# A change to a kernel

A Trainium2 kernel in raw Bass. Each change is traced through the code before it is run; then its result is given, and at the end why.

## The inputs

From the reference program:

~~~python
D_MODEL = 1024
BATCH = 1
SEQ = 512
DEPTH = 2
CONF_WIDTH = 512
CONF_KERNEL = 31
SC_WIDTH = 512
SC_KERNEL = 3
MLA_HEADS = 8
QK_NOPE = 64
QK_ROPE = 32
V_HEAD = 64
Q_LORA = 384
KV_LORA = 256
MLA_WIDTH = MLA_HEADS * V_HEAD
ROPE_THETA = 10000.0
Q_BLOCK = 128
N_BRANCH = 3
LN_EPS = 1e-5
RMS_EPS = 1e-6
DEEPNORM_ALPHA = (2 * DEPTH) ** 0.25
DEEPNORM_BETA = (8 * DEPTH) ** -0.25
ADA_SCALE = 0.5
IN_SIZES = (2 * CONF_WIDTH, CONF_WIDTH, 3 * SC_WIDTH, SC_WIDTH, Q_LORA, KV_LORA, QK_ROPE, MLA_WIDTH, N_BRANCH * D_MODEL)
D_IN = 2 * CONF_WIDTH + CONF_WIDTH + 3 * SC_WIDTH + SC_WIDTH + Q_LORA + KV_LORA + QK_ROPE + MLA_WIDTH + N_BRANCH * D_MODEL
CTX_LEN = 256
GRID_W = 64
N_MIXERS = 2
EXPAND = 2
D_INNER = EXPAND * D_MODEL
MLSTM_HEADS = 4
MLSTM_HEAD_DIM = D_INNER // MLSTM_HEADS
CHUNK = 64
CONV_K = 3
FOURIER_GROUPS = 8
FOURIER_GROUP_DIM = D_INNER // FOURIER_GROUPS
N_MLSTM_LAYERS = (DEPTH + 1) // 2
N_FOURIER_LAYERS = DEPTH // 2
EPS = 1e-6
H = MLSTM_HEADS
def setup_inputs(seed=0):
    out = dict(first_inputs(seed))
    for name, value in second_inputs(seed + 1).items():
        if name != "x":
            out[name + "_2"] = value
    return out
def setup_inputs(seed=0):
    import zlib
    import numpy as np
    out = dict(_drawn_inputs(seed))
    spreads = {}
    factors = {'b_ada': 8.0,
     'conv_a_w': 2.808,
     'conv_a_b': 8.0,
     'ln_a_g': 8.0,
     'ln_a_b': 8.0,
     'q_norm_g': 8.0,
     'kv_norm_g': 8.0,
     'w_uq': 8.0,
     'w_ukv': 4.372,
     'w_c_out': 4.558,
     'm_conv_b_2': 3.446,
     'm_b_i_2': 8.0}
    for name, (base, spread) in spreads.items():
        noise = np.random.default_rng([zlib.crc32(name.encode()), seed]).standard_normal(out[name].shape)
        drawn = base * np.exp(spread * noise) if base else spread * noise
        out[name] = __import__('jax').numpy.asarray(drawn.astype(out[name].dtype))
    for name, factor in factors.items():
        out[name] = (out[name] * factor).astype(out[name].dtype)
    return out
~~~

## The kernel

This version passes the check below. Parts that the changes do not touch are left out, as marked.

~~~python
from contextlib import ExitStack
import numpy as np
import concourse.bass as bass
from concourse import mybir
F32 = mybir.dt.float32
F32R = mybir.dt.float32r
I32 = mybir.dt.int32
ACT = mybir.ActivationFunctionType
ALU = mybir.AluOpType
AX = mybir.AxisListType.X
D = 1024
KT = D // 128
S = 512
L1 = 2
# ... lines 15 to 23 left out
CTX = 256
SEQ = CTX + S
# ... lines 26 to 28 left out
MH = 4
DH = E2 // MH
NC = DH // 128
FG = 8
FD = E2 // FG
# ... lines 34 to 36 left out
RING = 3
U_TMP = (0, 1, 3)
ADA_PARTS = 3 * D // S
PER_LAYER = 87
# ... lines 41 to 44 left out
NBLOCKS = BASE_F + 32 + 16
# ... lines 46 to 50 left out
for _l in range(L1):
# ... lines 52 to 64 left out
class Count:
# ... lines 66 to 73 left out
    def also(self, *label):
        assert label not in self.at, label
        self.at[label] = self.n
    def when(self, *label):
        return self.known[label] if self.known is not None else 1
def program(nc, io, known):
    ctx = ExitStack()
    with ctx:
# ... lines 82 to 88 left out
        KB = 1024
# ... lines 90 to 135 left out
        banks = [ctx.enter_context(nc.psum_tensor(f"bank{i}", [128, 512], F32)) for i in range(8)]
        x_park = nc.dram_tensor("x_park", [KT, 128, S], F32, kind="Internal").ap()
        pe_done, act_done, dve_done = sem("pe_done"), sem("act_done"), sem("dve_done")
# ... lines 139 to 149 left out
        kH, kL = at(124 * KB, [128, NC, SEQ], F32R), at(136 * KB, [128, NC, SEQ], F32R)
        qH, qL = at(148 * KB, [128, NC, S], F32R), at(156 * KB, [128, NC, S], F32R)
        qcH, qcL = at(164 * KB, [128, CTX], F32R), at(165 * KB, [128, CTX], F32R)
        xm_f = [at((166 + 3 * i) * KB, [128, SEQ]) for i in range(2)]
# ... lines 154 to 193 left out
        xm_park = nc.dram_tensor("xm_park", [MH, NC, 128, SEQ], F32, kind="Internal").ap()
        xc_park = nc.dram_tensor("xc_park", [MH, NC, 128, S], F32, kind="Internal").ap()
        s_park = nc.dram_tensor("s_park", [MH, 4, 128, SEQ], F32, kind="Internal").ap()
        ctx_landed, dft_landed, mask_landed = sem("ctx_landed"), sem("dft_landed"), sem("mask_landed")
        xm_parked, xc_parked = ([sem(f"{n}_parked{i}") for i in range(2)] for n in ("xm", "xc"))
        s_parked, xc_low = sem("s_parked"), sem("xc_low")
        xm_back, xc_back, s_back = sem("xm_back"), sem("xc_back"), sem("s_back")
        A_ORDER = [("x", 0, 0), ("gates", 0), ("x", 0, 1), ("x", 0, 2), ("x", 0, 3)]
        for h in range(MH):
            A_ORDER += [("x", h + 1, 0)] if h + 1 < MH else []
            A_ORDER += [("q", h, 0), ("q", h, 1), ("k", h, 0), ("k", h, 1)]
            A_ORDER += [("gates", h + 1)] + [("x", h + 1, c) for c in (1, 2, 3)] if h + 1 < MH else []
        AB = {key: BASE_A + i for i, key in enumerate(A_ORDER)}
        def B_Z(h): return BASE_B + PER_HEAD_B * h
        def B_W(h): return BASE_B + PER_HEAD_B * h + 8
        def B_FU(g): return BASE_F + (4 * g - 2 if g else 0)
# ... lines 210 to 215 stand in the diff
        cp, ca, cd = (Count(known and known[i]) for i in range(3))
        p, a, d = cp.mark, ca.mark, cd.mark
        P, A, Dn = cp.when, ca.when, cd.when
        def V(name, l=0, j=0, n=1):
# ... lines 220 to 239 left out
        def _(sp):
# ... lines 241 to 260 left out
            for l in range(L1):
                groups = ADA_PARTS // 2 - (l == L1 - 1)
                with sp.Fori(0, groups) as i:
                    load_two_groups(i, l)
                if l == L1 - 1:
                    load_two_groups(groups, l, ahead=0)
                last = PER_LAYER if l == 0 else NBLOCKS - PER_LAYER - RING
                with sp.Fori(24, last // RING) as i:
# ... lines 269 to 271 left out
        def _(pool):
# ... lines 273 to 279 left out
            for b in range(BASE_A, BASE_B):
                low_part(b, b % RING)
                for h in range(MH):
# ... lines 283 to 291 left out
        def _(act):
            split = [0]
            def split_to(n):
                while split[0] < min(n, NBLOCKS):
# ... lines 296 to 299 left out
                    act.activation(w_hi[b % RING][:], w_raw[b % RING][:], ACT.Copy).then_inc(weights_hi, 1)
# ... lines 301 to 315 left out
            def layer_out(l, j):
                act.wait_ge(dve_done, Dn(l, "x_norm", j))
                act.activation(x[:, j, :], x[:, j, :], ACT.Identity, bias=V("ln_b", l, j), scale=V("ln_g", l, j))\
                    .then_inc(act_done, a(l, "y", j))
            def u_high(l, j):
# ... lines 321 to 323 left out
                act.activation(uH[:, j, :], tmp[U_TMP[j % 3]][:], ACT.Copy).then_inc(act_done, a(l, "uH", j))
            def norm_squares(tiles, js, cols, label, tmp=tmp, ready=None):
                for j in js:
                    if ready:
                        act.wait_ge(*ready(j))
                    if j >= 2:
                        act.wait_ge(pe_done, P(*label, "sq", j - 2))
                    act.activation(tmp[j % 2][:, 0:cols], tiles[:, j, :], ACT.Square).then_inc(act_done, a(*label, "sq", j))
# ... lines 332 to 338 left out
            for l in range(L1):
                for j in range(KT):
                    if l:
                        layer_out(l - 1, j)
# ... lines 343 to 351 left out
                def evac(dst, bank, label, step, func=ACT.Copy, **kw):
# ... lines 353 to 356 left out
                def square(dst, src, label, j, free):
                    if free is not None:
                        act.wait_ge(pe_done, P(*free))
                    act.wait_ge(act_done, A(l, label, j))
                    act.activation(dst, src, ACT.Square).then_inc(act_done, a(l, label + "_sq", j))
# ... lines 362 to 371 left out
                for j in range(3):
                    act.wait_ge(dve_done, Dn(l, "qn", j))
                    act.activation(qnH[:, j, :], q_lat[:, j, :], ACT.Copy).then_inc(act_done, a(l, "qnH", j))
# ... lines 375 to 378 left out
                for j in range(2):
                    act.wait_ge(dve_done, Dn(l, "kn", j))
                    act.activation(knH[:, j, :], kv_lat[:, j, :], ACT.Copy).then_inc(act_done, a(l, "knH", j))
# ... lines 382 to 400 left out
                def probs_unit():
# ... lines 402 to 407 left out
                    act.activation(prob_t[:, u % 2, 0:n], banks[5][:, 0:n], ACT.Copy).then_inc(act_done, a(l, "probs_t", u))
# ... lines 409 to 430 left out
                for j in range(NA):
                    for k, name in enumerate(("xb", "gc", "gb", "bg")):
                        def mid(j=j, k=k, name=name):
                            act.wait_ge(pe_done, P(l, name, j))
                            if name == "xb":
                                if j:
                                    act.wait_ge(dve_done, Dn(l, "bc", j - 1))
                                act.activation(tmp[2][:], banks[k % 2][:], ACT.Copy).then_inc(act_done, a(l, "xb", j))
# ... lines 439 to 447 left out
                    act.activation(bH[:, j, :], tmp[1][:], ACT.Copy).then_inc(act_done, a(l, "bH", j))
# ... lines 449 to 458 left out
                for j in range(NA):
# ... lines 460 to 469 left out
                    act.activation(cH[:, j, :], tmp[1][:], ACT.Copy, scale=0.5).then_inc(act_done, a(l, "cH", j))
                def merge_gate(j, k):
                    q, c = divmod(j, 2)
# ... lines 473 to 500 left out
                for j in range(NA):
                    act.wait_ge(dve_done, Dn(l, "a_out", j))
                    act.activation(aH[:, j, :], a_acc[:, j, :], ACT.Copy, scale=0.25).then_inc(act_done, a(l, "aH", j))
                    if j:
                        merge_gate(1, j - 1)
                for q in range(4):
# ... lines 507 to 510 left out
                    for c in range(2):
# ... lines 512 to 516 left out
                        act.activation(mH[:, j, :], sig[3 * c][:], ACT.Copy, scale=0.5).then_inc(act_done, a(l, "mH", j))
                for j in range(KT):
# ... lines 519 to 523 left out
                    act.activation(tmp[j % 2][:], banks[j % 2][:], ACT.Copy, scale=ada[:, l, 2 * KT + j:2 * KT + j + 1])\
                        .then_inc(act_done, a(l, "wo", j))
                    split_to(B_O(l) + j + 1 + RING)
                    if j == 0:
# ... lines 528 to 530 left out
                        for i in range(KT):
                            src = io["x"][i] if l == 0 else x_park[i]
                            act.dma_start(x_old[:, i, :], src).then_inc(x_back, 16)
                    if l < L1 - 1:
# ... lines 535 to 541 left out
                    if 1 <= j <= 3:
                        norm_squares(ctx_x, range(3 * j - 3, min(3 * j, KT)), CTX, ("nc",), ctx_tmp)
# ... lines 544 to 546 left out
                        norm_high(cH2, i, CTX, ada[:, 3, i:i + 1], ("nc",), ctx_tmp)
                for j in range(KT):
                    act.wait_ge(dve_done, Dn(l, "x_cent", j))
                    if j >= 2:
                        act.wait_ge(pe_done, P(l, "x_sq", j - 2))
# ... lines 552 to 560 stand in the diff
            xms = [0]
            def xm_evac(h, c):
                n = xms[0]
                b = xm_f[c % 2]
                act.wait_ge(pe_done, P("xm", h, c))
                if h and c == 1:
                    act.wait_ge(s_parked, 64 * h)
                if n >= 2:
                    act.wait_ge(xm_parked[c % 2], 16 * (n // 2))
                    act.wait_ge(dve_done, Dn("xmL", *divmod(n - 2, NC)))
                act.activation(b[:, CTX:], banks[c % 2][:], ACT.Copy).then_inc(act_done, a("xm_l", h, c))
                act.activation(b[:, 0:CTX], banks[2 + c % 2][:, 0:CTX], ACT.Copy).then_inc(act_done, a("xm", h, c))
                act.wait_ge(act_done, A("xm", h, c))
                act.dma_start(xm_park[h, c], b[:]).then_inc(xm_parked[c % 2], 16)
                split_to(AB["x", h, c] + 1 + RING)
                if n:
# ... lines 577 to 605 stand in the diff
                    if h or e:
                        act.wait_ge(pe_done, P("gate_q", *divmod(NC * h + e - 1, NC)))
                        act.wait_ge(dve_done, Dn("qcL", *divmod(NC * h + e - 1, NC)))
# ... lines 609 to 614 stand in the diff
                    act.activation(kH[:, e, 0:CTX], banks[2 + e % 2][:, 0:CTX], ACT.Copy, scale=DH ** -0.5).then_inc(act_done, a("kcH", h, e))
                    if e % 2:
                        split_to(AB["k", h, e // 2] + 1 + RING)
                for i in range(4):
                    act.wait_ge(pe_done, P("scores", h, i))
                    if i:
                        act.wait_ge(s_parked, 16 * (4 * h + i))
# ... lines 622 to 638 stand in the diff
                act.activation(g_z[32:40, lo:hi], bank[96:104, 0:hi - lo], ACT.Copy).then_inc(act_done, a("g_low", lo))
            act.wait_ge(dve_done, Dn("g_abs"))
            act.activation(g_e[0:8, :], g_e[0:8, :], ACT.Exp).then_inc(act_done, a("g_exp"))
            act.wait_ge(act_done, A("g_exp"))
            act.activation(g_e[0:8, :], g_e[0:8, :], ACT.Ln, bias=ones[0:8, 0:1]).then_inc(act_done, a("g_ln"))
# ... lines 644 to 651 left out
            for i in range(2):
                act.wait_ge(xm_parked[i], 8 * NC * MH)
                act.wait_ge(xc_parked[i], 8 * NC * MH)
            act.wait_ge(s_parked, 64 * MH)
# ... lines 656 to 659 left out
            for h in range(MH):
# ... lines 661 to 664 left out
                for k in range(2):
                    act.wait_ge(pe_done, P("g_row", h, k))
                    act.activation(g_row[:, k, CTX:], banks[4 + k][:], ACT.Copy).then_inc(act_done, a())
                    act.activation(g_row[:, k, 0:CTX], banks[2 + k][:, 0:CTX], ACT.Copy).then_inc(act_done, a("g_row", h, k))
                def weights_dir(i):
# ... lines 670 to 679 left out
                    ca.also("w_dir", h, i)
                def values(tiles):
                    for t in tiles:
# ... lines 683 to 685 left out
                        act.activation(vH[:, t, :], banks[V_BANK[t]][:], ACT.Copy).then_inc(act_done, a("vH", h, t))
                def o_tanh(i):
                    act.wait_ge(pe_done, P("o", h, i))
                    act.wait_ge(dve_done, Dn("ya", *divmod(NC * h + i - 1, NC)) if h or i else Dn("m_cols"))
# ... lines 690 to 695 left out
                def turned(i):
                    act.wait_ge(pe_done, P("p_t", h, i))
                    if h or i:
                        act.wait_ge(pe_done, P("pv", *divmod(4 * h + i - 1, 4)))
                    act.activation(ptH[:, 0:CTX], banks[2][:, 0:CTX], ACT.Copy).then_inc(act_done, a())
                    act.activation(ptH[:, CTX:], banks[3][:], ACT.Copy).then_inc(act_done, a("ptH", h, i))
                def y_high(c):
# ... lines 703 to 705 left out
                    act.activation(yH[:, c, :], t2[2 + c % 2][:], ACT.Copy, scale=0.25).then_inc(act_done, a("yH", h, c))
# ... lines 707 to 724 left out
                if h + 1 < MH:
# ... lines 726 to 732 left out
                if h + 1 < MH:
# ... lines 734 to 738 left out
            norm_squares(x, range(KT), S, ("n1",), ready=lambda j: (dve_done, Dn("x2", MH - 1, j)))
# ... lines 740 to 745 left out
            act.activation(dft1H[:].rearrange("p k c -> p (k c)"), d_raw[:, 0:512], ACT.Copy).then_inc(act_done, a())
            act.activation(dft2H[:].rearrange("p k c -> p (k c)"), d_raw[:, 512:], ACT.Copy).then_inc(act_done, a("dftH"))
            def fu_evac(g):
                for c in range(2):
# ... lines 750 to 752 left out
                    act.activation(f_uH[:, c, :], banks[c][:], ACT.Copy).then_inc(act_done, a("f_uH", g, c))
                    split_to(B_FU(g) + c + 1 + RING)
            def fy_evac(g):
                for t in range(4):
# ... lines 757 to 759 left out
                    act.activation(f_yH[:, t, :], banks[F_BANK[t % 3]][:, 0:256], ACT.Copy).then_inc(act_done, a("f_yH", g, t))
            def fz_evac(g):
# ... lines 762 to 764 left out
                act.activation(f_b[:], banks[5][:, 0:HP], ACT.Copy, scale=V("not_first")).then_inc(act_done, a("f_b", g))
# ... lines 766 to 771 left out
                for c in range(2):
                    act.wait_ge(dve_done, Dn("fy", g, c))
                    act.activation(fyH[:, 2 * g + c, :], f_s[c][:], ACT.Copy, scale=0.5).then_inc(act_done, a("fyH", g, c))
# ... lines 775 to 785 left out
            norm_squares(x, range(KT), S, ("nf",), (f_s[0], f_s[1], f_rstd), ready=lambda j: (dve_done, Dn("x3", j)))
# ... lines 787 to 792 left out
        def _(dve):
            def wd(*label):
                dve.wait_ge(dve_done, Dn(*label) if label else cd.n)
            def wa(*label):
                dve.wait_ge(act_done, A(*label))
            def wp(*label):
                dve.wait_ge(pe_done, P(*label))
            def low(dst, src, hi, *label):
                dve.tensor_tensor(dst, src, hi.bitcast(F32), ALU.subtract).then_inc(dve_done, d(*label))
            def twice_sigmoid_times(dst, tanh, by, *label):
                dve.scalar_tensor_tensor(dst, tanh, 1.0, by, ALU.add, ALU.mult).then_inc(dve_done, d(*label))
            def low_of(scale, dst, src, hi, *label):
                dve.scalar_tensor_tensor(dst, src, scale, hi.bitcast(F32), ALU.mult, ALU.subtract).then_inc(dve_done, d(*label))
# ... lines 806 to 839 left out
            def first_ada_part(part):
# ... lines 841 to 846 left out
                for k in range(KT):
                    src, c = ada_first[4 * part + k // 2][:, k % 2, :], c_act[:, k, 0:1]
                    if k == 0:
                        dve.tensor_scalar(acc[:], src, c, None, ALU.mult).then_inc(dve_done, d())
                    else:
                        wd()
                        dve.scalar_tensor_tensor(acc[:], src, c, acc[:], ALU.mult, ALU.add).then_inc(dve_done, d())
                cd.also("ada_first", part)
            def ada_out(row, bias, first, n, at=0):
                dve.tensor_tensor(ada[:, row, first:first + n], banks[7][:, at + first:at + first + n],
                                  V("b_ada", bias, first, n), ALU.add).then_inc(dve_done, d())
            made = [0]
            def products(block):
                l, at = divmod(block, PER_LAYER)
                while made[0] < 16 * ADA_PARTS * (l + 1):
# ... lines 862 to 867 left out
                    acc, src, c = ada_acc[g % 2][which], ada_raw[k % 2], c_act[:, tile, col:col + 1]
                    dve.wait_ge(ada_landed[k % 2], 16 * (k // 2 + 1))
                    if tile == 0:
                        dve.wait_ge(ada_taken, 4 + 6 * l + g - 1)
                        dve.tensor_scalar(acc[:], src[:], c, None, ALU.mult).then_inc(ada_sums, 1)
                    else:
                        dve.wait_ge(ada_sums, made[0] - (l and 1))
                        dve.scalar_tensor_tensor(acc[:], src[:], c, acc[:], ALU.mult, ALU.add).then_inc(ada_sums, 1)
# ... lines 876 to 906 left out
            for l in range(L1):
# ... lines 908 to 975 left out
                unit, conv = [0], [0]
# ... lines 977 to 1005 left out
                def conv_a(n):
                    while n and conv[0] < conv_ready[0] * TAPS_A:
                        j, k = conv[0] // TAPS_A, conv[0] % TAPS_A
                        src = a_pad[:, j, k:k + S]
                        if k == 0:
                            wd()
                            dve.tensor_scalar(a_acc[:, j, :], src, V("conv_a_w", l, j * TAPS_A), V("conv_a_b", l, j),
                                              ALU.mult, ALU.add).then_inc(dve_done, d(l, "tap", j, 0))
                        else:
                            wd(l, "tap", j, k - 1)
                            dve.scalar_tensor_tensor(a_acc[:, j, :], src, V("conv_a_w", l, j * TAPS_A + k), a_acc[:, j, :],
                                                     ALU.mult, ALU.add).then_inc(dve_done, d(l, "tap", j, k))
                        conv[0] += 1
# ... lines 1019 to 1042 left out
                for j in range(NA):
# ... lines 1044 to 1071 left out
                    def mid(j=j):
# ... lines 1073 to 1076 left out
                        cd.also(l, "bsilu", j)
# ... lines 1078 to 1089 left out
                assert conv[0] == NA * TAPS_A
                for j in range(NA):
# ... lines 1092 to 1096 left out
                    cd.also(l, "csilu", j)
# ... lines 1098 to 1139 left out
                for which, (bias, _, row) in enumerate(ADA_PAIR[l]):
                    ada_out(row, bias, 0, 3 * KT, 3 * KT * which)
                cd.also("ada_out", l)
                dve.wait_ge(x_back, 16 * KT * (l + 1))
                for j in range(KT):
# ... lines 1145 to 1147 left out
                    if l == L1 - 1 and j == 5:
# ... lines 1149 to 1151 left out
                    if l == L1 - 1 and j == 6:
# ... lines 1153 to 1161 left out
            for j in range(KT):
                x_norm(L1 - 1, j)
            norm_scales(2, 0)
            norm_recip(S, ("n0",))
            norm_parts(x, uH, uL, range(KT), S, lambda j: ada[:, 2, j:j + 1], ("n0",))
            wd()
            dve.memset(grid_pad[:], 0.0).then_inc(dve_done, d())
            dve.memset(line_pad[:], 0.0).then_inc(dve_done, d())
            dve.memset(gate_w[:].bitcast(F32), 0.0).then_inc(dve_done, d("frames"))
# ... lines 1171 to 1196 stand in the diff
            def spread_gates(h):
                b = AB["gates", h]
                dve.wait_ge(weights_lo, b + 1)
                if h:
                    wp("gate_k", h - 1, NC - 1)
                wd()
                for n, src in enumerate((w_hi[b % RING], w_lo[b % RING])):
                    v = src[:, 0:12 * 16].bitcast(F32).rearrange("p (t g) -> p t g", g=16)
                    for k in range(2):
                        o = 64 * n + 32 * k
                        dve.tensor_copy(gate_w[:, :, o:o + 8], v[:, :, 8 * k:8 * k + 8]).then_inc(dve_done, d())
                cd.also("gate_w", h)
# ... lines 1209 to 1241 stand in the diff
                                         ALU.add, ALU.add).then_inc(dve_done, d())
                dve.scalar_tensor_tensor(g_z[0:8, lo:hi], bank[32:40, 0:hi - lo], V("m_b_f")[32:40, :], g_z[32:40, lo:hi],
                                         ALU.add, ALU.add).then_inc(dve_done, d())
            wd()
# ... lines 1246 to 1254 left out
            for k in range(2):
                for op, src, dst in ((ALU.add, g_lf, g_F[k]), (ALU.max, None, g_M[k])):
                    if op is ALU.max:
                        wd()
                        G = g_G if k == 0 else g_Mb
                        dve.tensor_tensor(G[0:8, :], g_in[0:8, :], g_F[k][0:8, :], ALU.subtract).then_inc(dve_done, d())
                        src = G
                        wd()
                    last = 0.0
                    for s_v, o_v, one in zip(spans(k, src), spans(k, dst), (g_one[0:8, 0:CTX], g_one[0:8, CTX:])):
                        dve.tensor_tensor_scan(o_v, one, s_v, last, ALU.mult, op).then_inc(dve_done, d())
                        wd()
                        last = dst[0:8, CTX - 1:CTX] if k == 0 else dst[0:8, 0:1]
# ... lines 1268 to 1276 left out
            def diag(h, i):
# ... lines 1278 to 1280 left out
                for k, m in enumerate((mask, mask_b)):
                    dve.tensor_tensor(w_dir[:, k, d0:d0 + 128], g_row[:, k, d0:d0 + 128], m[:], ALU.add).then_inc(dve_done, d())
                cd.also("w_diag", h, i)
            def weigh(h, i):
# ... lines 1285 to 1288 left out
                for n, (k, lo, hi) in enumerate(((0, 0, d1), (1, 0, CTX), (1, d0, SEQ))):
# ... lines 1290 to 1302 left out
                if h or i:
                    wp("p_t", *divmod(4 * h + i - 1, 4))
# ... lines 1305 to 1311 left out
                cd.also("p_sum", h, i)
            for h in range(MH):
# ... lines 1314 to 1443 left out
        def _(pe):
            def product(out, wh, wl, xh, xl, start, stop):
                pe.matmul(out, wh, xh, start=start, stop=False)
                pe.matmul(out, wh, xl, start=False, stop=False)
                return pe.matmul(out, wl, xh, start=False, stop=stop)
# ... lines 1449 to 1466 left out
            def first_chunks(out, b, labels, ready):
                for k in range(KT):
                    pe.wait_ge(dve_done, ready(k))
# ... lines 1470 to 1505 left out
            for l in range(L1):
# ... lines 1507 to 1621 left out
                for j in range(NA):
                    for k, name in enumerate(("xb", "gc", "gb", "bg")):
# ... lines 1624 to 1650 left out
                def merge(jj, k):
                    n = 3 * jj + k
                    b = B_Y(l) + 9 * (jj // 2) + 3 * (jj % 2) + k
                    pe.wait_ge(*((act_done, A(l, "mg", *divmod(n - 2, 3))) if n >= 2 else (dve_done, Dn(l, "csilu_", 2 + n))))
# ... lines 1655 to 1661 left out
                cp.also(l, "a_mean")
# ... lines 1663 to 1669 left out
                for q in range(4):
# ... lines 1671 to 1674 left out
                    for c in range(2):
                        jj = 2 * q + c
                        for k in range(3):
# ... lines 1678 to 1684 left out
                            if n >= 5:
                                pe.wait_ge(dve_done, Dn(l, "gy", *divmod(n - 5, 3)))
# ... lines 1687 to 1691 left out
                for j in range(KT):
# ... lines 1693 to 1695 left out
                    if l == L1 - 1 and 2 <= j <= 4:
# ... lines 1697 to 1702 left out
                cp.also(l, "x_mean")
# ... lines 1704 to 1706 left out
            norm_sums(range(KT), S, ("n0",))
            def pair(b, slots, lat, con, bank, label, free, end):
                for f in free:
                    pe.wait_ge(*f)
                pe.wait_ge(weights_lo, b + 1)
                for n, s in enumerate(slots):
                    wh, wl = w_at(b, s)
                    first, last = n == 0, n == len(slots) - 1
                    product(banks[bank][:], wh, wl, *lat(n), first, last)
                    mm = product(banks[2 + bank][:, 0:CTX], wh, wl, *con(n), first, last)
                mm.then_inc(pe_done, p(*label))
                if end:
                    cp.also("block", b)
            def gate(kt, lat, con, label, free):
                for f in free:
                    pe.wait_ge(*f)
                first, last = gates_n[0] == 0, gates_n[0] == 3 * NC * MH - 1
                w = gate_w[:, kt, :]
                for n in range(2):
                    pe.matmul(banks[7][:], w, lat[n], start=(first and n == 0), stop=(last and n == 1))
                    mm = pe.matmul(banks[6][:, 0:CTX], w, con[n], start=(first and n == 0), stop=(last and n == 1))
# ... lines 1728 to 1731 left out
            def xm(h, c):
                n = xs[0]
                free = []
                if n >= 2:
                    free = [(act_done, A("xm", *divmod(n - 2, NC)))]
                if h and c < 2:
                    free = [(dve_done, Dn("kL", h - 1, 2 + c, 1)) if c else (act_done, A("xm", h - 1, 2))]
# ... lines 1739 to 1745 stand in the diff
                xs[0] += 1
            def gate_x(h, c):
                free = [(dve_done, Dn("xmL", h, c))]
                if c == 0:
                    free.append((dve_done, Dn("gate_w", h)))
                gate(GV + c, (xmH[:, CTX:], xmL[:, CTX:]), (xmH[:, 0:CTX], xmL[:, 0:CTX]), ("gate_x", h, c), free)
                if c == 0:
                    cp.also("block", AB["gates", h])
            def gate_q(h, e):
                gate(GQ + e, (qH[:, e, :], qL[:, e, :]), (qcH[:], qcL[:]), ("gate_q", h, e), [(dve_done, Dn("qcL", h, e))])
            def gate_k(h, e):
                gate(GK + e, (kH[:, e, CTX:], kL[:, e, CTX:]), (kH[:, e, 0:CTX], kL[:, e, 0:CTX]), ("gate_k", h, e),
                     [(dve_done, Dn("kL", h, e, 1))])
            def projected(name, h, e, free):
                xcl = lambda k: (xcH[:, k, CTX:], xcL[:, k, CTX:])
                xcc = lambda k: (xcH[:, k, 0:CTX], xcL[:, k, 0:CTX])
                pair(AB[name, h, e // 2], [4 * (e % 2) + k for k in range(NC)], xcl, xcc, e % 2, (name, h, e), free, e % 2 == 1)
            for k in range(KT):
                pe.wait_ge(dve_done, Dn("n0", "uL", k))
                for c in range(2):
                    if k == 0:
                        pe.wait_ge(weights_lo, AB["x", 0, c] + 1)
                    product(banks[c][:], *w_at(AB["x", 0, c], k), uH[:, k, :], uL[:, k, :], k == 0, k == KT - 1)
            pe.wait_ge(dve_done, Dn("nc", "uL", KT - 1))
            for c in range(2):
                for k in range(KT):
                    mm = product(banks[2 + c][:, 0:CTX], *w_at(AB["x", 0, c], k), cH2[:, k, :], cL2[:, k, :], k == 0, k == KT - 1)
                mm.then_inc(pe_done, p("xm", 0, c))
                cp.also("block", AB["x", 0, c])
                xs[0] += 1
            gate_x(0, 0)
            for c in (2, 3):
                xm(0, c)
                gate_x(0, c - 1)
            for h in range(MH):
                if h + 1 < MH:
                    xm(h + 1, 0)
                gate_x(h, NC - 1)
                b = AB["q", h, 0]
                pe.wait_ge(act_done, A("xm", h + 1, 0) if h + 1 < MH else A("xm", h, 2))
                for k in range(NC):
                    pe.wait_ge(xc_low, NC * h + k + 1)
                    for e in range(2):
                        if k == e == 0:
                            pe.wait_ge(weights_lo, b + 1)
                        if k == 0 and e:
                            pe.wait_ge(act_done, A("xm", h, 3))
                        w = w_at(b, 4 * e + k)
                        product(banks[e][:], *w, xcH[:, k, CTX:], xcL[:, k, CTX:], k == 0, k == NC - 1)
                        mm = product(banks[2 + e][:, 0:CTX], *w, xcH[:, k, 0:CTX], xcL[:, k, 0:CTX], k == 0, k == NC - 1)
                        if k == NC - 1:
                            mm.then_inc(pe_done, p("q", h, e))
                cp.also("block", b)
# ... lines 1799 to 1802 left out
                for e in range(NC):
                    projected("k", h, e, [(dve_done, Dn("kL", h, e - 2, 1) if e >= 2 else Dn("qcL", h, 2 + e))])
                    if e == 0:
                        gate_q(h, NC - 1)
                    else:
# ... lines 1808 to 1819 stand in the diff
                    for c in (1, 2, 3):
                        xm(h + 1, c)
                        if c > 1:
                            gate_x(h + 1, c - 1)
            cp.also("gates")
            def o_chunk(h, i):
                if h or i:
                    pe.wait_ge(*((act_done, A("o", h, i - 1)) if i else (dve_done, Dn("x2", h - 1, 4))))
                else:
                    pe.wait_ge(dve_done, Dn("kL", MH - 1, 3, 1))
                u_chunk(banks[0], B_Z(h) + 2 * i, ("o", h, i))
            def z_chunk(h, i):
                if h or i:
                    pe.wait_ge(dve_done, Dn("z_gate", h, i - 1) if i else Dn("x2", h - 1, 5))
                u_chunk(banks[1], B_Z(h) + 2 * i + 1, ("z", h, i))
            o_chunk(0, 0)
            pe.wait_ge(dve_done, Dn("g_G"))
            for i in range(4):
                for k, rows in enumerate(g_M + g_m):
# ... lines 1839 to 1841 left out
            for h in range(MH):
                def values(tiles):
                    for t in tiles:
                        if t >= 4:
                            pe.wait_ge(dve_done, Dn("vL", h, t - 4))
                        elif t >= 2:
                            pe.wait_ge(act_done, A("g_row", h, 1))
                        elif h:
# ... lines 1850 to 1860 left out
                def weighted_values(i):
                    pe.wait_ge(dve_done, Dn("ptL", h, i))
                    pe.wait_ge(dve_done, Dn("h_c", h, i - 2) if i >= 2 else Dn("vL", h, 5))
                    for t in range(6):
                        mm = product(banks[4 + i % 2][:], ptH[:, 128 * t:128 * (t + 1)], ptL[:, 128 * t:128 * (t + 1)],
# ... lines 1866 to 1903 left out
                for c in range(NC):
                    pe.wait_ge(dve_done, Dn("yL", h, c))
                    for j in range(4):
# ... lines 1907 to 1912 left out
                        mm = product(banks[W_BANK[j]][:], wh, wl, yH[:, c, :], yL[:, c, :], c == 0, c == NC - 1)
                        if c == NC - 1:
                            mm.then_inc(pe_done, p("out", h, j))
                            if j % 2:
                                cp.also("block", b)
# ... lines 1918 to 1927 left out
            def st1(g):
                pe.wait_ge(dve_done, Dn("f_uL", g, 1))
                for t in range(4):
                    if g or t >= 3:
                        pe.wait_ge(dve_done, Dn("f_yYL", g, 0) if t == 3 else Dn("f_yYL", g - 1, 3 if t == 0 else t))
                    for k in range(2):
                        mm = product(banks[F_BANK[t % 3]][:, 0:256], f_uH[:, k, 128 * t:128 * (t + 1)], f_uL[:, k, 128 * t:128 * (t + 1)],
                                     dft1H[:, k, :], dft1L[:, k, :], k == 0, k == 1)
                    mm.then_inc(pe_done, p("st1", g, t))
            def st2(g):
# ... lines 1938 to 1940 left out
                for bank, part, table in ((4, 0, 0), (5, 1, 4), (6, 1, 0)):
                    for t in range(4):
                        mm = product(banks[bank][:, 0:HP], f_yH[:, t, 128 * part:128 * (part + 1)], f_yL[:, t, 128 * part:128 * (part + 1)],
# ... lines 1944 to 1968 left out
    return cp.at, ca.at, cd.at
# ... lines 1970 to 1974 left out
def block_of(tiles):
    b = np.zeros((128, BLK), np.float32)
    for i, t in enumerate(tiles):
        b[:, i * 128:(i + 1) * 128] = t
    return b
def layer_blocks(g, l):
# ... lines 1981 to 1983 left out
    part = {n: w[:, off[i]:off[i + 1]] for i, n in enumerate(("a", "ag", "b", "bg", "q", "kv", "kr", "cg", "mg"))}
# ... lines 1985 to 2042 left out
def second_blocks(g):
    w = g["m_w_in_2"][0]
    xm, o, z = (tiles_of(w[:, i * E2:(i + 1) * E2]) for i in range(3))
# ... lines 2046 to 2068 left out
    order = np.concatenate([np.r_[0:128, 128, 255:128:-1] + FD * q for q in range(FG)])
# ... lines 2070 to 2115 left out
def kernel(**inputs):
# ... lines 2117 to 2119 left out
    def build(known):
        nc = bacc.Bacc("TRN2", target_bir_lowering=False, num_devices=1)
        io = {n: nc.dram_tensor(n, a.shape, mybir.dt.from_np(a.dtype), kind="ExternalInput").ap() for n, a in arrays.items()}
        io["out"] = nc.dram_tensor("out", (KT, 128, S), F32, kind="ExternalOutput").ap()
# ... lines 2124 to 2128 left out
~~~

## The check

Each version is built for the chip and then run in the instruction-level simulator with its race detector on. The run must end, and the outputs must be finite and agree with the reference within bounds. A version can fail by a data race, a semaphore race, a deadlock, NaN or inf, wrong values, a read of memory that it has not written, or a refusal by the build. The simulator fills memory that was never written with NaN and refuses most reads of bytes that still belong to an earlier tile. The race detector takes semaphore waits and drains, with what follows from them, as order. Queue order serves between TensorE's matmuls and transposes, except in the row-tile case below; on another engine it does not order a compute instruction's write after an earlier compute instruction's read, whatever the distance. It also counts as data races, when nothing orders them, two engines on one PSUM bank and 32-partition quadrant, reads included; two matmuls from different row tiles of one tiling mode into one bank and quadrant; and two Pool instructions in which different Q7 cores both read or both write the same 16 partitions, the cores being counted from each operand's start partition. A wait on an engine's compute instruction covers its earlier compute instructions. Most reads of SBUF or PSUM bytes last written under another tensor's name are refused, padding included.

## Change 1, to the kernel above

~~~diff
--- before.py
+++ after.py
@@ -210,6 +210,7 @@
         def B_FZ(g): return BASE_F + 4 * g + (4 if g + 1 < FG else 2)
         B_FO = BASE_F + 4 * FG
         F_BANK = (2, 3, 7)
+        S_BANK = ((4, 5), (0, 2))
         V_BANK = (6, 7, 2, 3, 6, 7)
         W_BANK = (0, 1, 6, 7)
         GQ, GK, GV = 0, NC, 2 * NC
@@ -552,9 +553,11 @@
                     act.activation(tmp[j % 2][:], x[:, j, :], ACT.Square).then_inc(act_done, a(l, "x_sq", j))
                 act.wait_ge(pe_done, P(l, "x_sq", KT - 1))
                 act.activation(tmp[2][:], banks[3][:], ACT.Sqrt, bias=eps_ln[:], scale=1.0 / D).then_inc(act_done, a(l, "x_std"))
-            for j in range(KT):
-                layer_out(L1 - 1, j)
-            norm_squares(x, range(KT), S, ("n0",), ready=lambda j: (act_done, A(L1 - 1, "y", j)))
+            for j in range(KT + 1):
+                if j < KT:
+                    layer_out(L1 - 1, j)
+                if j:
+                    norm_squares(x, [j - 1], S, ("n0",), ready=lambda j: (act_done, A(L1 - 1, "y", j)))
             norm_std(S, KT, ("n0",))
             for j in range(KT):
                 norm_high(uH, j, S, ada[:, 2, j:j + 1], ("n0",))
@@ -577,29 +580,40 @@
                     act.wait_ge(pe_done, P("gate_x", *divmod(n - 1, NC)))
                     act.wait_ge(dve_done, Dn("xmL", *divmod(n - 1, NC)))
                 act.activation(xmH[:], b[:], ACT.Copy).then_inc(act_done, a("xmH", h, c))
+                xms[0] += 1
+            def pads(h, c):
+                n, b = NC * h + c, xm_f[c % 2]
                 act.wait_ge(dve_done, Dn("conv", *divmod(n - 1, NC)) if n else Dn("frames"))
                 act.activation(grid_pad[:, 1:GR + 1, 1:GW + 1], b[:, CTX:].rearrange("p (r w) -> p r w", w=GW), ACT.Copy)\
                     .then_inc(act_done, a())
                 act.activation(line_pad[:, 1:CTX + 1], b[:, 0:CTX], ACT.Copy).then_inc(act_done, a("pads", h, c))
-                xms[0] += 1
-            def xc_evac(h, c):
+            def xc_tanh(h, c):
                 act.wait_ge(dve_done, Dn("conv", h, c))
                 act.activation(c_sig[:], c_acc[c % 2][:], ACT.Tanh).then_inc(act_done, a("c_tanh", h, c))
+            def xc_high(h, c):
                 act.wait_ge(dve_done, Dn("xc", h, c))
                 act.dma_start(xc_park[h, c], c_acc[c % 2][:, CTX:]).then_inc(xc_parked[c % 2], 16)
                 if h:
                     act.wait_ge(pe_done, P("k", h - 1, NC - 1))
                 act.activation(xcH[:, c, :], c_acc[c % 2][:], ACT.Copy).then_inc(act_done, a("xcH", h, c))
-            xm_evac(0, 0)
+            def next_tile(h, c, before):
+                xm_evac(h, c)
+                if before:
+                    xc_tanh(*before)
+                pads(h, c)
+                if before:
+                    xc_high(*before)
+            next_tile(0, 0, None)
             act.wait_ge(dve_done, Dn("gate_w", 0))
             split_to(AB["gates", 0] + 1 + RING - 1)
-            xc_evac(0, 0)
             for c in (1, 2, 3):
-                xm_evac(0, c)
-                xc_evac(0, c)
+                next_tile(0, c, (0, c - 1))
             for h in range(MH):
                 if h + 1 < MH:
-                    xm_evac(h + 1, 0)
+                    next_tile(h + 1, 0, (h, NC - 1))
+                else:
+                    xc_tanh(h, NC - 1)
+                    xc_high(h, NC - 1)
                 for e in range(NC):
                     act.wait_ge(pe_done, P("q", h, e))
                     act.activation(qH[:, e, :], banks[e % 2][:], ACT.Copy).then_inc(act_done, a("qH", h, e))
@@ -609,6 +623,8 @@
                     act.activation(qcH[:], banks[2 + e % 2][:, 0:CTX], ACT.Copy).then_inc(act_done, a("qcH", h, e))
                     if e % 2:
                         split_to(AB["q", h, e // 2] + 1 + RING)
+                if h + 1 < MH:
+                    xc_tanh(h + 1, 0)
                 for e in range(NC):
                     act.wait_ge(pe_done, P("k", h, e))
                     act.activation(kH[:, e, CTX:], banks[e % 2][:], ACT.Copy, scale=DH ** -0.5).then_inc(act_done, a("kH", h, e))
@@ -622,17 +638,17 @@
                     else:
                         act.wait_ge(xm_parked[1], 32 * (h + 1))
                         act.wait_ge(dve_done, Dn("xmL", h, NC - 1))
-                    act.activation(xm_f[1][:, CTX:], banks[4][:], ACT.Copy).then_inc(act_done, a("s_l", h, i))
-                    act.activation(xm_f[1][:, 0:CTX], banks[5][:, 0:CTX], ACT.Copy).then_inc(act_done, a("s", h, i))
+                    latents, context = S_BANK[i % 2]
+                    act.activation(xm_f[1][:, CTX:], banks[latents][:], ACT.Copy).then_inc(act_done, a("s_l", h, i))
+                    act.activation(xm_f[1][:, 0:CTX], banks[context][:, 0:CTX], ACT.Copy).then_inc(act_done, a("s", h, i))
                     act.wait_ge(act_done, A("s", h, i))
                     act.dma_start(s_park[h, i], xm_f[1][:]).then_inc(s_parked, 16)
                 if h + 1 < MH:
-                    xc_evac(h + 1, 0)
+                    xc_high(h + 1, 0)
                     act.wait_ge(pe_done, P("block", AB["gates", h + 1]))
                     split_to(AB["gates", h + 1] + 1 + RING)
                     for c in (1, 2, 3):
-                        xm_evac(h + 1, c)
-                        xc_evac(h + 1, c)
+                        next_tile(h + 1, c, (h + 1, c - 1) if c > 1 else None)
             act.wait_ge(pe_done, P("gates"))
             for bank, lo, hi in ((banks[6], 0, CTX), (banks[7], CTX, SEQ)):
                 act.activation(g_in[0:8, lo:hi], bank[64:72, 0:hi - lo], ACT.Copy).then_inc(act_done, a())
@@ -1171,26 +1187,29 @@
             def xm_parts(h, c):
                 wa("xmH", h, c)
                 low(xmL[:], xm_f[c % 2][:], xmH[:], "xmL", h, c)
-            def conv(h, c):
+            def conv(h, c, first=0, last=12):
                 w = lambda k: V("m_conv_w", 0, 9 * (NC * h + c) + k)
                 bias = V("m_conv_b", 0, NC * h + c)
                 acc = c_acc[c % 2]
                 grid = acc[:, CTX:].rearrange("p (r w) -> p r w", w=GW)
                 line = acc[:, 0:CTX]
                 n = NC * h + c
-                if n >= 2:
+                if n >= 2 and first == 0:
                     dve.wait_ge(xc_low, n - 1)
                     dve.wait_ge(xc_parked[c % 2], 16 * (n // 2))
-                wa("pads", h, c)
+                if first == 0:
+                    wa("pads", h, c)
                 steps = [(grid, grid_pad[:, ky:ky + GR, kx:kx + GW], 3 * ky + kx) for ky in range(3) for kx in range(3)]
                 line_steps = [(line, line_pad[:, kx:kx + CTX], 3 + kx) for kx in range(3)]
-                for n, (out, src, k) in enumerate(line_steps[:1] + steps[:3] + line_steps[1:2] + steps[3:6] + line_steps[2:] + steps[6:]):
+                order = line_steps[:1] + steps[:3] + line_steps[1:2] + steps[3:6] + line_steps[2:] + steps[6:]
+                for out, src, k in order[first:last]:
                     if out is line and k == 3 or out is grid and k == 0:
                         dve.tensor_scalar(out, src, w(k), bias, ALU.mult, ALU.add).then_inc(dve_done, d())
                     else:
                         wd()
                         dve.scalar_tensor_tensor(out, src, w(k), out, ALU.mult, ALU.add).then_inc(dve_done, d())
-                cd.also("conv", h, c)
+                if last == len(order):
+                    cd.also("conv", h, c)
             def xc_parts(h, c):
                 wa("c_tanh", h, c)
                 twice_sigmoid_times(c_acc[c % 2][:], c_sig[:], c_acc[c % 2][:], "xc", h, c)
@@ -1209,33 +1228,37 @@
             wd()
             xm_parts(0, 0)
             spread_gates(0)
-            conv(0, 0)
-            xc_parts(0, 0)
-            for c in (1, 2, 3):
-                xm_parts(0, c)
+            for c in range(NC):
                 conv(0, c)
-                xc_parts(0, c)
+                if c + 1 < NC:
+                    xm_parts(0, c + 1)
+                    xc_parts(0, c)
             for h in range(MH):
                 if h + 1 < MH:
                     xm_parts(h + 1, 0)
+                xc_parts(h, NC - 1)
                 for e in range(NC):
                     wa("qH", h, e)
                     low(qL[:, e, :], banks[e % 2][:], qH[:, e, :], "qL", h, e)
                     wa("qcH", h, e)
                     low(qcL[:], banks[2 + e % 2][:, 0:CTX], qcH[:], "qcL", h, e)
+                    if h + 1 < MH:
+                        conv(h + 1, 0, 3 * e, 3 * e + 3)
                 for e in range(NC):
                     wa("kcH", h, e)
                     for k, (bank, lo, hi) in enumerate(((banks[e % 2], CTX, SEQ), (banks[2 + e % 2], 0, CTX))):
                         dve.scalar_tensor_tensor(kL[:, e, lo:hi], bank[:, 0:hi - lo], DH ** -0.5, kH[:, e, lo:hi].bitcast(F32),
                                                  ALU.mult, ALU.subtract).then_inc(dve_done, d("kL", h, e, k))
+                    if e == 0 and h + 1 < MH:
+                        xc_parts(h + 1, 0)
                 if h + 1 < MH:
                     spread_gates(h + 1)
-                    conv(h + 1, 0)
-                    xc_parts(h + 1, 0)
+                    xm_parts(h + 1, 1)
                     for c in (1, 2, 3):
-                        xm_parts(h + 1, c)
                         conv(h + 1, c)
-                        xc_parts(h + 1, c)
+                        if c < 3:
+                            xm_parts(h + 1, c + 1)
+                            xc_parts(h + 1, c)
             for bank, lo, hi in ((banks[6], 0, CTX), (banks[7], CTX, SEQ)):
                 wa("g_low", lo)
                 dve.scalar_tensor_tensor(g_in[0:8, lo:hi], bank[0:8, 0:hi - lo], V("m_b_i")[0:8, :], g_in[0:8, lo:hi],
@@ -1739,7 +1762,7 @@
                 if h and c == 2:
                     free = [(dve_done, Dn("kL", h - 1, 2, 1)), (dve_done, Dn("kL", h - 1, 3, 1))]
                 if h and c == 2:
-                    free.append((act_done, A("xm", h, 0)))
+                    free += [(act_done, A("xm", h, 0)), (act_done, A("s", h - 1, 3))]
                 b = AB["x", h, c]
                 pair(b, range(KT), lambda k: (uH[:, k, :], uL[:, k, :]), lambda k: (cH2[:, k, :], cL2[:, k, :]),
                      c % 2, ("xm", h, c), free, True)
@@ -1808,12 +1831,17 @@
                         gate_k(h, e - 1)
                 gate_k(h, NC - 1)
                 for i in range(4):
-                    if h or i:
-                        pe.wait_ge(act_done, A("s", *divmod(4 * h + i - 1, 4)))
+                    latents, context = S_BANK[i % 2]
+                    if i >= 2:
+                        pe.wait_ge(act_done, A("s", h, i - 2))
+                    elif i:
+                        pe.wait_ge(dve_done, Dn("kL", h, 2, 1))
+                    elif h:
+                        pe.wait_ge(act_done, A("s", h - 1, 2))
                     for k in range(NC):
                         qh, ql = qH[:, k, 128 * i:128 * (i + 1)], qL[:, k, 128 * i:128 * (i + 1)]
-                        product(banks[4][:], qh, ql, kH[:, k, CTX:], kL[:, k, CTX:], k == 0, k == NC - 1)
-                        mm = product(banks[5][:, 0:CTX], qh, ql, kH[:, k, 0:CTX], kL[:, k, 0:CTX], k == 0, k == NC - 1)
+                        product(banks[latents][:], qh, ql, kH[:, k, CTX:], kL[:, k, CTX:], k == 0, k == NC - 1)
+                        mm = product(banks[context][:, 0:CTX], qh, ql, kH[:, k, 0:CTX], kL[:, k, 0:CTX], k == 0, k == NC - 1)
                     mm.then_inc(pe_done, p("scores", h, i))
                 if h + 1 < MH:
                     gate_x(h + 1, 0)
~~~

### Trace

1. The hunks in order.
- `S_BANK = ((4, 5), (0, 2))` is a new bank table for the scores.
- ACT: `layer_out` of tile j+1 is issued ahead of the n0 square of tile j (`tmp`, `x`).
- ACT: `xm_evac`/`xc_evac` are split into `xm_evac`, `pads`, `xc_tanh`, `xc_high`, joined by `next_tile` (`xm_f`, `grid_pad`, `line_pad`, `c_sig`, `c_acc`, `xcH`).
- ACT: `xc_tanh(h + 1, 0)` moves between q and k; `xc_high(h + 1, 0)` comes after the scores.
- ACT: the scores are copied from the banks of `S_BANK[i % 2]`.
- DVE: `conv` takes a range of steps; conv(h+1, 0) runs in four pieces inside the q loop; `xm_parts` goes ahead of `xc_parts`.
- PE: `xm(h, 2)` also waits on `A("s", h - 1, 3)`.
- PE: the scores alternate banks, with new waits.

2. n0 squares. With j = 0 only `layer_out(0)` runs; j = 1 runs `layer_out(1)`, then square 0; j = 8 runs square 7. Each square keeps `ready` on its own y and, from tile 2, the wait on `P(*label, "sq", j - 2)`. `tmp` still alternates by tile number. Closed.

3. Head 0 convolution order. Could ACT and DVE wait on each other? ACT: xm_evac(0,0), pads(0,0), xm_evac(0,1) up to xmH(0,1), tanh(0,0), pads(0,1), xc_high(0,0). DVE: xmL(0,0), gate_w, conv(0,0), xmL(0,1), xc(0,0), conv(0,1). xmH(0,1) needs gate_x(0,0), which needs xmL(0,0) and gate_w; tanh(0,0) needs conv(0,0); conv(0,1) needs pads(0,1). All lead backwards. conv(0,2) waits for `xc_low` 1 and parked 16, both fed by xc_high(0,0), which precedes pads(0,2). No cycle in the printed lines. Where Pool makes `xc_low` among its blocks is left out, so whether the later xcH fits that place rests on those lines.

4. Overwrites from the regrouping. `xm_f[c % 2]` is rewritten two tiles later, while pads(n-2) reads it on ACT. pads(n-1) waits for conv(n-2), which waited for pads(n-2), and precedes xm_evac(n). For `xm_f[1]` under s(h,0), the reader is pads(h,3). conv(h,3) is waited on by pads(h+1,0), or at h = 3 by xc_tanh(3,3). `c_sig` is rewritten only after xc_high of the preceding tile waited for `Dn("xc", ...)`. Closed.

5. conv(h+1,0) in pieces 0:3, 3:6, 6:9, 9:12. The first piece waits for pads(h+1,0), which ACT issues before q(h,0), and for xc_low 4h+3, which covers tile (h,2), the last user of `c_acc[0]`. Steps 0 and 1 initialise line and grid; every later step does `wd()`, so the interleaved q low parts do not break the sums. The label falls only at `last == 12`. tanh(h+1,0) waits for that after the q loop, and xc(h+1,0) follows kL(h,0,1), whose kcH ACT issues after that tanh. xc_high(h+1,0) waits for k(h,3) and comes after the scores, so `xcH` of head h is no longer read. `conv(h+1,1)` needs xc_low 4h+4, given by (h,3). No cycle.

6. Score banks inside a head. At i = 0, banks 4 and 5 were last read by s(h-1,2), and the wait names it. At i = 1, banks 0 and 2 were last read for k tile 2, and `Dn("kL", h, 2, 1)` covers DVE's reads and, through kcH, ACT's. At i = 2, s(h,0); at i = 3, s(h,1). All of kL is covered by `gate_k(h, NC - 1)` just before. Closed.

7. Who next writes banks 0 and 2 after s(h,3)? For h = 0, 1, 2, xm(h+1,0) came earlier and was evacuated before q. xm(h+1,1) uses banks 1 and 3. xm(h+1,2) uses 0 and 2 and now waits for `A("s", h - 1, 3)` in its own numbering. That closes three heads.

8. At h = 3 there is no xm(4,2). After scores(3,3), PE reaches `cp.also("gates")` and `o_chunk(0, 0)`. That takes the else branch, `pe.wait_ge(dve_done, Dn("kL", MH - 1, 3, 1))`, then `u_chunk(banks[0], B_Z(h) + 2 * i, ("o", h, i))`. Bank 0 now holds scores(3,3), which ACT copies by `act.activation(xm_f[1][:, CTX:], banks[latents][:], ACT.Copy)` with latents = 0. The kL wait was met before scores(3,0) and says nothing of that copy. In the version before, the scores lay in banks 4 and 5, so kL named bank 0's last reader.

9. Could the weight wait of `u_chunk` order it? Its body is left out, but a wait on `weights_lo` for block BASE_B would be its natural one. The last block of `A_ORDER` is k(3,1) = BASE_B - 1, and ACT at k(3,3) runs `split_to(AB["k", h, e // 2] + 1 + RING)`, up to BASE_B + 3 exclusive. So the high part of BASE_B is made before any score copy of head 3, and Pool's low part can follow at once. Its increment does not carry s(3,3). `u_chunk` is generic, given a bank, block and label; its callers state the bank waits.

10. Timing agrees. s(3,3) starts only after scores(3,3) ends, and also waits for `s_parked` 16·15, a DMA of the preceding tile. PE may start the o product into bank 0 immediately. The Trainium skill's PSUM page says that TensorE writing and ScalarE reading one bank and quadrant together raise a collision with no arbitration, and that the guard must be by bank. The later `s_parked, 64 * MH` wait stands on ACT, not ahead of PE's write.

11. Weighing. The regrouped ACT and DVE order shows no cycle on printed lines, with Pool's hidden placing as the remaining doubt. The unguarded write of bank 0 by o_chunk(0,0) against the copy of scores(3,3) has nothing to order it. It should be reported as a race on bank 0, before any wrong values are compared.

Verdict before the run: it fails with a data race (chance of passing: 5 in 100).

### Result

The version failed with a data race.

~~~text
PsumBankConflict: PSUM bank conflict (core 0): Activation READ(bank0) and the earlier PE WRITE(bank0) both use PSUM bank 0, partitions 0-31, and nothing orders them: the earlier instruction is PE instruction #6951 and engine Activation is only synchronized with PE instructions through #6946.
Prior Instruction I-17914 :  PE Matmult out=[dt.float32@bank0_set:[[512, 128], [1, 512]]] in=[dt.float32r@t3_32768_51_set+512:[[4096, 128], [1, 512]], dt.float32r@t7_61440_55_set+128:[[1024, 128], [1, 128]]] start_tensor_calc=False stop_tensor_calc=False tile_size=(128, 128) tile_position=(0, 0) 
Current Instruction I-3902 : ACT Activation wait:S[s_parked]>=240 out=[dt.float32@t113_173056_161_set+256:[[768, 128], [1, 512]]] in=[dt.float32@bank0_set:[[512, 128], [1, 512]], 0, 1, 0] func=ActivationFunctionType.Copy  update:S[act_done]++1
~~~

## Trying a fix

Step 8 found this fault. The Activation read of bank 0, waiting on `s_parked` >= 240 = 16·15, is the latents copy of s(3,3). PE #6951 is a matmul of `o_chunk(0, 0)`; Activation's order reaches only #6946. That chunk's `kL` wait must become one on `A("s", MH - 1, 3)`.

~~~diff
--- before.py
+++ after.py
@@ -1855,5 +1855,5 @@
                     pe.wait_ge(*((act_done, A("o", h, i - 1)) if i else (dve_done, Dn("x2", h - 1, 4))))
                 else:
-                    pe.wait_ge(dve_done, Dn("kL", MH - 1, 3, 1))
+                    pe.wait_ge(act_done, A("s", MH - 1, 3))
                 u_chunk(banks[0], B_Z(h) + 2 * i, ("o", h, i))
             def z_chunk(h, i):
~~~

The new wait covers s(3,3) and its latents copy before it, so both reads end before PE writes bank 0. `gate_k(3, 3)` already waited for the dropped `kL` count. No cycle shows: ACT reaches s(3,3) without any o product. Banks 2, 4 and 5 stay behind `g_G`, which follows ACT's gate copies. The remaining risk is a later fault in left-out lines that this stop hid. Chance of passing: 90 in 100.

The patched version passed the check.

The run confirms that this one wait clears the reported race and that no other fault stops the version; it was not run on a chip. The patch cures the fault and keeps all of the change. The overlap of the first o product with the latents copy of s(3,3) was the fault itself; the context copy reads bank 2, so the order against it is more than bank 0 needs. "must become one on `A("s", MH - 1, 3)`" is too strong: `A("s_l", MH - 1, 3)` already covers bank 0's copy.

## Why change 1 failed

The deciding rule is in the message and in the Trainium skill's PSUM page: a TensorE write and a ScalarE read of one bank and quadrant must be ordered. Before the change, scores used banks 4 and 5, and the kL wait covered bank 0's readers. The page reports errors and wrong data where the two accesses overlap, so on a chip the results could be wrong; the version was not run there.

The trace in hindsight. Step 8 decided it; step 7 isolated head 3 and step 10 gave the right 16·15. A phrase in step 8 is false: "kL named bank 0's last reader". `Dn("kL", MH - 1, 3, 1)` names tile 3, whose context read is in bank 2 + 1 = 3; it covers bank 0's DVE reader, tile 2, only because a wait covers an engine's earlier instructions. Step 9 reasoned about the left-out `u_chunk` body; the message settles that no weight wait ordered the pair. The Pool doubt of steps 3 and 11 names no fault: the patched version leaves those lines as they are, and its pass settles the doubt for the simulator.

To carry over. When an accumulator is moved to another PSUM bank, list that bank's next writer after every trip, the last included, where the loop's usual successor is missing, and check that a wait ahead of it covers the new reader, by name, through a later compute instruction or a drain of the same engine, or through an engine that had itself waited for one of these.
